# A change to a kernel

A Trainium2 kernel in Tile. Each change is traced through the code before it is run; then its result is given, and at the end why.

## The inputs

From the reference program:

~~~python
D_MODEL = 2048
BATCH = 1
SEQ = 256
DEPTH = 1
DEC_BATCH = 8
DEC_SEQ = 4
PAST_LEN = 2048
PAGE_SIZE = 128
D_MIX = D_MODEL
D_CONV = D_MIX // 2
N_CONV_HEADS = 4
D_POOL = D_MIX - D_CONV
N_POOL_GROUPS = 4
POOL_GROUP_W = D_POOL // N_POOL_GROUPS
POOL_WINDOWS = (2, 4, 8, 16)
POOL_MAX = 16
CONV_W = 31
D_FF = 4 * D_MODEL
D_IN = 2 * D_CONV + D_POOL
EPS = 1e-6
kernel_name = "hymba_style_conformer_conv_multiscale_pool_decoder_step"
_drawn_inputs = setup_inputs
def setup_inputs(seed: int = 0) -> dict:
    key = jax.random.key(seed)
    ks = jax.random.split(key, 20)
    n = jax.random.normal
    f32 = jnp.float32
    return {
        "x_prompt": n(ks[0], (BATCH, SEQ, D_MODEL), f32),
        "x_sample": n(ks[1], (DEC_BATCH, DEC_SEQ, D_MODEL), f32),
        "state_conv": 0.5 * n(ks[2], (DEPTH, DEC_BATCH, CONV_W - 1, D_CONV), f32),
        "state_pool": n(ks[3], (DEPTH, DEC_BATCH, POOL_MAX - 1, D_POOL), f32),
        "norm1_g": 1.0 + 0.02 * n(ks[4], (DEPTH, D_MODEL), f32),
        "w_in": n(ks[5], (DEPTH, D_MODEL, D_IN), f32) * D_MODEL ** -0.5,
        "b_in": 0.02 * n(ks[6], (DEPTH, D_IN), f32),
        "conv_w": n(ks[7], (DEPTH, CONV_W, D_CONV), f32) * CONV_W ** -0.5,
        "conv_b": 0.02 * n(ks[8], (DEPTH, D_CONV), f32),
        "ln_g": 1.0 + 0.02 * n(ks[9], (DEPTH, D_CONV), f32),
        "ln_b": 0.02 * n(ks[10], (DEPTH, D_CONV), f32),
        "pool_w": n(ks[11], (DEPTH, N_POOL_GROUPS, POOL_GROUP_W, POOL_GROUP_W), f32) * POOL_GROUP_W ** -0.5,
        "pool_scale": 1.0 + 0.1 * n(ks[12], (DEPTH, D_POOL), f32),
        "w_out": n(ks[13], (DEPTH, D_MIX, D_MODEL), f32) * D_MIX ** -0.5,
        "norm2_g": 1.0 + 0.02 * n(ks[14], (DEPTH, D_MODEL), f32),
        "w_ff1": n(ks[15], (DEPTH, D_MODEL, D_FF), f32) * D_MODEL ** -0.5,
        "w_ff2": n(ks[16], (DEPTH, D_FF, D_MODEL), f32) * D_FF ** -0.5,
        "norm_f": 1.0 + 0.02 * n(ks[17], (D_MODEL,), f32),
    }
def setup_inputs(seed=0):
    import zlib
    import numpy as np
    out = dict(_drawn_inputs(seed))
    spreads = {}
    factors = {'conv_b': 3.792, 'ln_g': 6.448, 'ln_b': 7.948, 'norm2_g': 3.435, 'norm_f': 2.812}
    for name, (base, spread) in spreads.items():
        noise = np.random.default_rng([zlib.crc32(name.encode()), seed]).standard_normal(out[name].shape)
        drawn = base * np.exp(spread * noise) if base else spread * noise
        out[name] = __import__('jax').numpy.asarray(drawn.astype(out[name].dtype))
    for name, factor in factors.items():
        out[name] = (out[name] * factor).astype(out[name].dtype)
    return out
~~~

## The kernel

This version passes the check below.

~~~python
import itertools
from contextlib import ExitStack, contextmanager, nullcontext
import concourse.bass as bass
import concourse.tile as tile
from concourse import mybir
from concourse._compat import with_exitstack
from concourse.masks import make_identity
F32 = mybir.dt.float32
F32R = mybir.dt.float32r
AF = mybir.ActivationFunctionType
ALU = mybir.AluOpType
AX = mybir.AxisListType
PSUM = bass.MemoryType.PSUM
P = 128
D = 2048
SEQ = 256
NB, NS = 8, 4
T = SEQ + NB * NS
TB = T // 3
DC = DP = 1024
DFF = 8192
CW = 31
CH = CW - 1
PH = 15
POOL_MAX = 16
EPS = 1e-6
KT = D // P
N8 = DC // P
WINDOWS = (2, 4, 8, 16)
FCH = 2048
US = CH + NS
UO = CH + SEQ
UL = UO + NB * US
ZS = PH + NS
ZO = PH + SEQ
ZL = ZO + NB * ZS
LATER = 1000000
GROUPS = (3, 2, 1, 0)
SEQUENCE = [(_s[0], int(_s[1])) for _s in "c0 c1 c2 c3 c4 p3 c5 p2 P3 c6 p1 P2 p0 P1 c7 P0".split()]
def weight_blocks():
    yield "pool_w", 0, (0, P)
    for kind, i in SEQUENCE:
        if kind != "P":
            cols = (i * P, DC + i * P) if kind == "c" else (2 * DC + 2 * i * P, 2 * DC + (2 * i + 1) * P)
            for r in range(0, D, 1024):
                yield "w_in", r, cols
    for r in (DC, 0):
        for c in range(0, D, 256):
            yield "w_out", r, (c, c + P)
    for ch in range(0, DFF, FCH):
        for c in range(ch, ch + FCH, 256):
            for r in range(0, D, 1024):
                yield "w_ff1", r, (c, c + P)
        for c in range(0, D, 256):
            for r in range(ch, ch + FCH, 1024):
                yield "w_ff2", r, (c, c + P)
TURN = "110100" * 4 + "01" * 6 + "1100" * 3
WAYS = {"c2": "GVGV", "c3": "GDGG", "c4": "GDGD", "p3": "GDDG", "c5": "GDGD", "c": "GGGV", "p": "GVVG", "w0": "VV", "w": "GG", "ff": "VV"}
VEC = (("norm1_g", 16), ("b_in", 24), ("conv_b", 8), ("ln_g", 8), ("ln_b", 8), ("pool_scale", 8), ("norm2_g", 16), ("norm_f", 16))
OFF, NV = {}, 0
for _k, _n in VEC:
    OFF[_k] = NV
    NV += _n
NG = VEC[0][1]
CWO = NV
NV += N8 * CW
@with_exitstack
def trunk_kernel(ctx: ExitStack, tc: tile.TileContext, io):
    nc = tc.nc
    const = ctx.enter_context(tc.tile_pool(name="const", bufs=1))
    rowp = ctx.enter_context(tc.tile_pool(name="rowp", bufs=2))
    wraw = ctx.enter_context(tc.tile_pool(name="wraw", bufs=6))
    wspl = ctx.enter_context(tc.tile_pool(name="wspl", bufs=5))
    actp = ctx.enter_context(tc.tile_pool(name="actp", bufs=8))
    tmpp = ctx.enter_context(tc.tile_pool(name="tmpp", bufs=8))
    prdp = ctx.enter_context(tc.tile_pool(name="prdp", bufs=2))
    acc = ctx.enter_context(tc.tile_pool(name="acc", bufs=2, space=PSUM))
    cvp = ctx.enter_context(tc.tile_pool(name="cvp", bufs=2, space=PSUM))
    msp = ctx.enter_context(tc.tile_pool(name="msp", bufs=1, space=PSUM))
    seen = {}
    def nm(s):
        seen[s] = seen.get(s, 0) + 1
        return f"{s}{seen[s]}"
    @contextmanager
    def later(by=LATER):
        tc.cur_priority += by
        yield
        tc.cur_priority -= by
    def row(name):
        return rowp.tile([P, T], F32, name=nm(name), tag="row")
    def rows(t):
        return t[:, 1:3, :], t[:, 0:4:3, :]
    def act2(name, **kw):
        return rows(actp.tile([P, 4, T], F32R, name=nm(name), **(kw or {"tag": "act"})))
    def tmp(name, n=T, tag="tmp", bufs=2):
        return tmpp.tile([P, n], F32, name=nm(name), tag=tag, bufs=bufs)
    def ms(name):
        return msp.tile([P, 2, 512], F32, name=nm(name), tag="ms")
    def f32(t):
        return t.bitcast(F32)
    def both(r):
        return r[:, None, :T].to_broadcast([P, 2, T])
    def windows(ap, n):
        (step, parts), (far, groups), (near, size) = ap.ap
        return bass.AP(ap.tensor, ap.offset, [[step, parts], [far, groups], [near, size - n + 1], [near, n]])
    def samples(ap, n):
        return ap.rearrange("p (b t) -> p b t", t=n)
    vec = const.tile([P, NV], F32, name="vec")
    xT = const.tile([P, KT, T], F32, name="xT")
    u_all = const.tile([P, N8, UL], F32, name="u_all")
    zp = ctx.enter_context(tc.tile_pool(name="zp", bufs=1))
    z_all = zp.tile([P, N8, ZL], F32, name="z_all", tag="z")
    def v(key, j):
        return vec[:, OFF[key] + j : OFF[key] + j + 1]
    def raw_tile():
        return wraw.tile([P, 4, 256], F32, name=nm("wr"), tag="wr")
    blocks = iter(range(5, io["w"].shape[0]))
    def load():
        src, raw = io["w"][next(blocks)], []
        for h in range(2):
            raw.append((raw_tile(), src[:, 4 * h : 4 * h + 4, :]))
            nc.sync.dma_start(*raw[-1])
        return raw
    def load_pool(g):
        raw, src = raw_tile(), io["w"][0]
        nc.sync.dma_start(raw[:, 0:2, :], src[:, 2 * g : 2 * g + 2, :])
        return raw
    raws = []
    def by_pair(t):
        return t[:].rearrange("p (i k) c -> p i k c", i=2)
    def first_weights(k, queue, blocks):
        src = io["w"][1 + k // 8 : 4 + k // 8 : 2].rearrange("b p k c -> p b k c")
        queue.dma_start(raws[k // 2][:, blocks], src[:, blocks, k % 8 : k % 8 + 2, :])
    def first_load(k):
        raws.append(by_pair(raw_tile()))
        nc.sync.dma_start(xT[:, k : k + 2, :], io["xT"][:, k : k + 2, :])
        if k:
            first_weights(k, nc.sync, slice(0, 2))
        else:
            first_weights(k, nc.scalar, slice(0, 1))
            first_weights(k, nc.sync, slice(1, 2))
    nc.sync.dma_start(vec[:, 0:NG], io["vec"][:, 0:NG])
    for k in range(0, 12, 2):
        first_load(k)
    ones = const.tile([P, P], F32, name="ones")
    nc.vector.memset(ones, 1.0 / DC)
    few = const.tile([P, 1], F32, name="few")
    def load_table(func, src):
        return nc.scalar.activation(few[: src.shape[0], :], src, func)
    load_table(AF.Sqrt, ones[:, 0:1])
    warm = ms("warm")
    for j in range(9):
        nc.tensor.matmul(warm[:, 0, 0:P], ones, ones, start=True, stop=True)
    ident = const.tile([TB, TB], F32, name="ident", padded_shape=[TB, TB + 40])
    make_identity(nc, ident)
    rcnt = const.tile([P, 2 * POOL_MAX - 3], F32, name="rcnt")
    for w in WINDOWS:
        for t in range(w - 1):
            nc.gpsimd.memset(rcnt[:, w - 2 + t : w - 1 + t], w / (t + 1))
    nc.gpsimd.memset(u_all[:, :, 0:CH], 0.0)
    means = const.tile([P, P], F32R, name="means")
    nc.vector.tensor_scalar(means, ones, DC / D, None, op0=ALU.mult)
    cst = const.tile([P, 32], F32, name="cst")
    eps, mean_d = cst[:, 0:1], cst[:, 1:2]
    nc.vector.memset(eps, EPS)
    nc.vector.memset(mean_d, 1.0 / D)
    def inverse_root(mean, root, y, out):
        nc.vector.reciprocal(y, root)
        nc.vector.scalar_tensor_tensor(out=root, in0=mean, scalar=EPS, in1=y, op0=ALU.add, op1=ALU.mult)
        nc.vector.scalar_tensor_tensor(out=root, in0=root, scalar=-0.5, in1=y, op0=ALU.mult, op1=ALU.mult)
        nc.vector.scalar_tensor_tensor(out=out, in0=root, scalar=1.5, in1=y, op0=ALU.add, op1=ALU.mult)
    def rsqrt_sums(parts, scale, after=None):
        pq = ms("pt")
        pt = pq[:, 0, :]
        for n, t in enumerate(parts):
            for j in range(3):
                last = mm(pt[:TB, j : j + 1], t[:, j * TB : (j + 1) * TB], ones[:, 0:1], start=n + j == 0, stop=n == len(parts) - 1 and j == 2)
        st = const.tile([TB, 12], F32, name=nm("st"))
        s = [st[:, 3 * j : 3 * j + 3] for j in range(4)]
        nc.vector.tensor_scalar(s[0], pt[:TB, 0:3], scale * DC, EPS, op0=ALU.mult, op1=ALU.add)
        nc.scalar.activation(s[1], s[0], AF.Sqrt)
        if after is not None:
            load_table(after, s[1][:, 0:1])
        nc.vector.reciprocal(s[2], s[1])
        nc.vector.tensor_tensor(s[3], s[2], s[2], op=ALU.mult)
        nc.vector.scalar_tensor_tensor(out=s[3], in0=s[3], scalar=-0.5, in1=s[0], op0=ALU.mult, op1=ALU.mult)
        nc.vector.scalar_tensor_tensor(out=s[2], in0=s[3], scalar=1.5, in1=s[2], op0=ALU.add, op1=ALU.mult)
        return s[2], pq[:, 1, :T], last
    def spread(sums):
        s, pr, _ = sums
        for j in range(3):
            last = mm(pr[:, j * TB : (j + 1) * TB], s[:, j : j + 1].to_broadcast([TB, P]), ident, start=j == 0, stop=j == 2)
        return pr, last
    turns = {}
    def split_part(raw, src, hi, lo, way):
        nc.scalar.copy(hi, raw)
        if way == "D":
            nc.scalar.activation(lo, f32(hi), AF.Copy, scale=-1.0)
            nc.gpsimd.dma_start(lo, src, accum_op=ALU.add)
        elif way == "V":
            nc.vector.tensor_tensor(lo, raw, f32(hi), op=ALU.subtract)
        else:
            for j in range(0, raw.shape[1], 2):
                nc.gpsimd.tensor_tensor(lo[:, j : j + 2, :], raw[:, j : j + 2, :], f32(hi[:, j : j + 2, :]), op=ALU.subtract)
    def spl():
        return [wspl.tile([P, 4, 256], F32R, name=nm("w" + part), tag="w" + part) for part in ("hi", "lo")]
    def columns(hi, lo, k, m):
        return hi[:, k, m * P : (m + 1) * P], lo[:, k, m * P : (m + 1) * P]
    def split(halves, stage="ff"):
        parts = []
        for raw, src in halves:
            turns[stage] = turns.get(stage, -1) + 1
            parts.append(spl())
            ways = WAYS.get(stage) or WAYS[stage[0]]
            split_part(raw, src, *parts[-1], ways[turns[stage] % len(ways)])
        return lambda k, m: columns(*parts[k // 4], k % 4, m)
    chain = []
    def mm(*args, **kw):
        with tc.issue_after(chain[-1]) if chain else nullcontext():
            last = nc.tensor.matmul(*args, **kw)
        if chain:
            chain[0] = last.ins
        return last
    def gemm(banks, rhs, m_outer=False, between={}, classes="", by_part=False):
        n = len(rhs)
        gets = ready.pop(0)
        todo, begins = [], {}
        if by_part:
            for k in range(0, n, 2):
                sets = [range(len(banks))] if k else [range(2), range(2, len(banks))]
                for last, ms_ in enumerate(sets, 1 - len(sets)):
                    for part, (w, x) in enumerate(((0, 0), (1, 0), (0, 1))):
                        if last == 0:
                            begins[len(todo)] = (k, None, k + 1)[part]
                        todo += [(k + (1 - d if x else d), m, w, x) for m in ms_ for d in range(2)]
        else:
            pairs = [(k, m) for k in range(0, n, 2) for m in range(len(banks))]
            if m_outer:
                pairs.sort(key=lambda km: km[1])
            for k, m in pairs:
                if m == 0:
                    begins[len(todo)] = k
                todo += [(k + d, m, w, x) for d, w, x in ((0, 0, 0), (1, 0, 0), (0, 1, 0), (1, 1, 0), (1, 0, 1), (0, 0, 1))]
        head = todo[: len(classes)]
        for j, c in enumerate(classes):
            todo[j] = next(p for p in head if (p[0] + p[3]) % 2 == int(c))
            head.remove(todo[j])
        ends = {m: [f(j for j, p in enumerate(todo) if p[1] == m) for f in (min, max)] for m in range(len(banks))}
        ahead = None
        for j, (k, m, w, x) in enumerate(todo):
            if begins.get(j) in between:
                ahead = between[begins[j]]()
            with tc.issue_after(ahead.ins) if ahead is not None and not chain else nullcontext():
                last = mm(banks[m][:, :T], gets[k // 8](k % 8, m)[w], rhs[k][x], start=j == ends[m][0], stop=j == ends[m][1])
        ready.extend(itertools.islice(weights, 1))
        return last.ins
    def bank2():
        return acc.tile([P, 2, 512], F32, name=nm("ac"), tag="ac")
    def each(bk):
        return [bk[:, m, :] for m in range(2)]
    def halves(x2):
        return [(x2[0][:, m, :], x2[1][:, m, :]) for m in range(2)]
    hx, firsts = [], []
    def first_split(k0):
        firsts.append([by_pair(t) for t in spl()])
        raw, hi, lo = raws[k0 // 2], *firsts[k0 // 2]
        blocks = [slice(i, i + 1) for i in range(2)] if k0 < 4 else [slice(0, 2)]
        hx.extend(halves(act2("hx")))
        nc.scalar.copy(hi[:, blocks[0]], raw[:, blocks[0]])
        for k in range(k0, k0 + 2):
            if k == 0:
                nc.vector.tensor_scalar(hx[k][0], xT[:, k, :], v("norm1_g", k), None, op0=ALU.mult)
            else:
                nc.scalar.activation(hx[k][0], xT[:, k, :], AF.Copy, scale=v("norm1_g", k))
        for b in blocks[1:]:
            nc.scalar.copy(hi[:, b], raw[:, b])
        for b in blocks:
            nc.vector.tensor_tensor(lo[:, b], raw[:, b], f32(hi[:, b]), op=ALU.subtract)
        for k in (k0 + 1, k0):
            hh, hl = hx[k]
            nc.vector.scalar_tensor_tensor(out=hl, in0=xT[:, k, :], scalar=v("norm1_g", k), in1=f32(hh), op0=ALU.mult, op1=ALU.subtract)
    for k in range(0, KT, 2):
        if k >= 12:
            first_load(k)
        first_split(k)
    nc.sync.dma_start(vec[:, NG:NV], io["vec"][:, NG:NV])
    korder = [2 * g + m for g in GROUPS for m in range(2)]
    def pool_weights(g):
        raw, (hi, lo) = load_pool(g), spl()
        split_part(raw[:, 0:2, :], None, hi[:, 0:2, :], lo[:, 0:2, :], "V")
        return lambda k, m: columns(hi, lo, k, m)
    def weight_groups():
        yield [lambda k, m, h=h: [t[:, m // 2, k % 2, m % 2 * P : (m % 2 + 1) * P] for t in firsts[4 * h + k // 2]] for h in range(2)]
        for kind, i in SEQUENCE[2:]:
            yield [pool_weights(i)] if kind == "P" else [split(load(), f"{kind}{i}") for _ in range(2)]
        for j in range(8):
            get = split(load(), f"w{j}")
            yield [lambda k, m, get=get: get(korder[k], m)]
        for _ in range(8):
            yield [split(load())]
        for _ in range(2 * DFF // 256):
            yield [split(load()) for _ in range(2)]
    weights = weight_groups()
    ready = [next(weights)]
    scratch = z_all[:].rearrange("p k t -> p (k t)")[:, 0 : 5 * 2 * T].rearrange("p (n k t) -> p n k t", n=5, t=T)
    tot = [scratch[:, 0], scratch[:, 1]]
    def squares():
        nc.scalar.copy(scratch[:, :, :, 0:1], f32(firsts[2][0])[:, 1, 1, 0:10].rearrange("p (n k t) -> p n k t", n=5, t=1))
        for q in range(8):
            xq = xT[:, 2 * q : 2 * q + 2, :]
            a = q // 4
            dst = scratch[:, 2 + q % 3] if q % 4 else tot[a]
            nc.scalar.activation(dst, xq, AF.Square)
            if q % 4:
                nc.vector.tensor_tensor(tot[a], tot[a], dst, op=ALU.add)
        nc.vector.tensor_tensor(tot[0], tot[0], tot[1], op=ALU.add)
        nc.vector.tensor_tensor(tot[0][:, 0, :], tot[0][:, 0, :], tot[0][:, 1, :], op=ALU.add)
        return [tot[0][:, 0, :]]
    rb = row("rb")
    cs, pcs = [], []
    sum_c = tmpp.tile([P, 2, T], F32, name="sum_c", tag="ag2", bufs=2)
    def history(i):
        nc.sync.dma_start(u_all[:, i, UO:UL], io["hist_c"][:, i, :])
    def conv_products(i, **kw):
        history(i)
        banks = each(bank2())
        gemm(banks, hx, **kw)
        return banks
    def conv_pair(i, banks):
        up = u_all[:, i, 0:UO]
        us = samples(u_all[:, i, UO:UL], US)
        ta, gate = [b[:, :T] for b in banks]
        for b in (gate, ta):
            nc.vector.tensor_tensor(b, b, rb, op=ALU.mult)
        tg = tmpp.tile([P, 2, T], F32, name=nm("tg"), tag="ag", bufs=2)[:, 0, :]
        nc.scalar.activation(tg, gate, AF.Sigmoid, bias=v("b_in", 8 + i))
        for out, a, b in ((up[:, CH:UO], ta[:, :SEQ], tg[:, :SEQ]), (us[:, :, CH:US], samples(ta[:, SEQ:T], NS), samples(tg[:, SEQ:T], NS))):
            nc.vector.scalar_tensor_tensor(out=out, in0=a, scalar=v("b_in", i), in1=b, op0=ALU.add, op1=ALU.mult)
        if i % 2 == 0:
            cs.append(actp.tile([P, 2, T], F32, name=nm("c"), tag="c", bufs=4))
        c = cs[i // 2][:, i % 2, :]
        with later():
            if i % 2 == 0:
                pcs.append(cvp.tile([P, 2, SEQ], F32, name=nm("pc"), tag="cv"))
            pc = pcs[i // 2][:, i % 2, :]
            cwv = vec[:, CWO + i * CW : CWO + (i + 1) * CW]
            nc.scalar.activation(pc, up[:, 0:SEQ], AF.Identity, bias=v("conv_b", i), scale=cwv[:, 0:1])
            for w in range(1, CW):
                dst = pc if w < CW - 1 else c[:, 0:SEQ]
                nc.vector.scalar_tensor_tensor(out=dst, in0=up[:, w : w + SEQ], scalar=cwv[:, w : w + 1], in1=pc, op0=ALU.mult, op1=ALU.add)
            prd = prdp.tile([P, NB, NS, CW + 1], F32, name=nm("prd"), tag="prd")
            nc.scalar.activation(prd[:, :, :, CW], ones[:, 0 : NB * NS].rearrange("p (b t) -> p b t", t=NS), AF.Identity, bias=v("conv_b", i), scale=0.0)
            nc.gpsimd.tensor_tensor(prd[:, :, :, 0:CW], windows(us, CW), cwv[:, None, None, :].to_broadcast([P, NB, NS, CW]), op=ALU.mult)
            cso = c[:, SEQ:T]
            nc.vector.tensor_reduce(samples(cso, NS), prd, axis=AX.X, op=ALU.add)
            if i % 2 and 1 < i < N8 - 1:
                for m in range(2):
                    nc.gpsimd.tensor_tensor(sum_c[:, m, :], (cs[0] if i == 3 else sum_c)[:, m, :], cs[i // 2][:, m, :], op=ALU.add)
            if i == N8 - 2:
                for part in (sum_c[:, 1, :], c):
                    nc.gpsimd.tensor_tensor(sum_c[:, 0, :], sum_c[:, 0, :], part, op=ALU.add)
    dd = {}
    def pool_group(g):
        nc.sync.dma_start(z_all[:, 2 * g : 2 * g + 2, ZO:ZL], io["hist_p"][:, 2 * g : 2 * g + 2, :])
        bk = bank2()
        gemm(each(bk), hx)
        z = z_all[:, 2 * g : 2 * g + 2, :]
        tz = tmpp.tile([P, 2, T], F32, name=nm("tz"), tag="ag", bufs=2)
        nc.vector.tensor_tensor(tz, bk[:, :, :T], both(rb), op=ALU.mult)
        for m in range(2):
            b_in = v("b_in", 16 + 2 * g + m)
            nc.scalar.activation(z[:, m, PH:ZO], tz[:, m, 0:SEQ], AF.Identity, bias=b_in)
            nc.scalar.activation(samples(z[:, m, ZO:ZL], ZS)[:, :, PH:ZS], samples(tz[:, m, SEQ:T], NS), AF.Identity, bias=b_in)
        s, w = z, 1
        while w < WINDOWS[g]:
            s2 = tmpp.tile([P, 2, ZL], F32, name=nm("s"), tag="s", bufs=2)
            for m in range(2):
                nc.gpsimd.tensor_tensor(s2[:, m, 2 * w - 1 :], s[:, m, 2 * w - 1 :], s[:, m, w - 1 : ZL - w], op=ALU.add)
            s, w = s2, 2 * w
        d = tmpp.tile([P, 2, T], F32, name=nm("d"), tag="ag2", bufs=2)
        first_sums = s[:, :, PH : PH + w - 1]
        nc.gpsimd.tensor_tensor(first_sums, first_sums, rcnt[:, None, w - 2 : 2 * w - 3].to_broadcast([P, 2, w - 1]), op=ALU.mult)
        nc.vector.scalar_tensor_tensor(out=d[:, :, 0:SEQ], in0=s[:, :, PH:ZO], scalar=1.0 / w, in1=z[:, :, PH:ZO], op0=ALU.mult, op1=ALU.subtract)
        news = [x[:, :, ZO:ZL].rearrange("p m (b t) -> p m b t", t=ZS)[:, :, :, PH:] for x in (s, z)]
        nc.gpsimd.tensor_scalar(news[0], news[0], 1.0 / w, None, op0=ALU.mult)
        nc.gpsimd.tensor_tensor(d[:, :, SEQ:T].rearrange("p m (b t) -> p m b t", t=NS), news[0], news[1], op=ALU.subtract)
        dh, dl = act2("dx", tag="p", bufs=4)
        nc.scalar.copy(dh, d)
        nc.vector.tensor_tensor(dl, d, f32(dh), op=ALU.subtract)
        dd[g] = dh, dl
    mixp = {}
    def pool_products(g):
        bk = ms("pp")
        gemm(each(bk), halves(dd[g]))
        for m, (mh, ml) in enumerate(halves(dd[g])):
            i = 2 * g + m
            nc.scalar.activation(mh, bk[:, m, :T], AF.Copy, scale=v("pool_scale", i))
            nc.vector.scalar_tensor_tensor(out=ml, in0=bk[:, m, :T], scalar=v("pool_scale", i), in1=f32(mh), op0=ALU.mult, op1=ALU.subtract)
            mixp[i] = (mh, ml)
    for i in range(2):
        history(i)
    diag = []
    pair0 = each(bank2())
    pair1 = [cvp.tile([P, 512], F32, name=nm("ac"), tag="cv") for m in range(2)]
    def first_sums():
        diag.append(rsqrt_sums(squares(), 1.0 / D, AF.Sigmoid))
        return diag[0][2]
    def first_rows():
        pr, last = spread(diag[0])
        nc.scalar.copy(rb, pr)
        return last
    chain.append(gemm(pair0 + pair1, hx, between={15: first_sums}, classes="01" * 18 + TURN, by_part=True))
    third = conv_products(2, between={2: first_rows}, classes="01" * 9 + TURN)
    nc.gpsimd.memset(z_all[:, :, 0:PH], 0.0)
    conv_pair(0, pair0)
    conv_pair(1, pair1)
    conv_pair(2, third)
    for kind, i in SEQUENCE[3:]:
        if (kind, i) == ("P", 1):
            chain.clear()
        if kind == "c":
            conv_pair(i, conv_products(i, classes=TURN if i == 5 else ""))
        elif kind == "p":
            pool_group(i)
        else:
            pool_products(i)
    load_table(AF.Sqrt, f32(mixp[1][0])[:, 0:1])
    with later(2 * LATER):
        nc.sync.dma_start(io["u_out"], u_all[:, :, UO - CH : UL])
        nc.sync.dma_start(io["z_out"], z_all[:, :, ZO - PH : ZL])
    norm = {}
    def ln_mean():
        norm["mean"] = ms("pmean")[:, 0, :T]
        mm(norm["mean"], ones, sum_c[:, 0, :], start=True, stop=False)
        return mm(norm["mean"], ones, cs[-1][:, 1, :], start=False, stop=True)
    def ln_sums():
        ssc = None
        for c in cs:
            nc.vector.tensor_tensor(c, c, norm["mean"][:, None, :].to_broadcast([P, 2, T]), op=ALU.subtract)
            q = tmpp.tile([P, 2, T], F32, name=nm("q2"), tag="ag" if ssc is None else "ag2", bufs=2)
            nc.scalar.activation(q, c, AF.Square)
            if ssc is None:
                ssc = q
            else:
                nc.vector.tensor_tensor(ssc, ssc, q, op=ALU.add)
        nc.vector.tensor_tensor(ssc[:, 0, :], ssc[:, 0, :], ssc[:, 1, :], op=ALU.add)
        norm["sums"] = rsqrt_sums([ssc[:, 0, :]], 1.0 / DC, AF.Silu)
        return norm["sums"][2]
    def ln_rows():
        norm["rows"], last = spread(norm["sums"])
        return last
    BETWEEN = {5: {4: ln_mean}, 6: {6: ln_sums}, 7: {2: ln_rows}}
    behind = nullcontext()
    for g in range(8):
        bk = bank2()
        with behind:
            last = gemm(each(bk), [mixp[k] for k in korder], between=BETWEEN.get(g, {}), classes=TURN if g == 2 else "")
        behind = tc.issue_after(last) if g > 3 else nullcontext()
        x2 = xT[:, 2 * g : 2 * g + 2, :]
        nc.vector.tensor_tensor(x2, x2, bk[:, :, :T], op=ALU.add)
    mixc = []
    for j, c in enumerate(cs):
        n = tmpp.tile([P, 2, T], F32, name=nm("n"), tag="ag", bufs=2)
        nc.vector.tensor_tensor(n, c, norm["rows"][:, None, :].to_broadcast([P, 2, T]), op=ALU.mult)
        for m in range(2):
            i = 2 * j + m
            nc.scalar.activation(n[:, m, :], n[:, m, :], AF.Silu, bias=v("ln_b", i), scale=v("ln_g", i))
        mh, ml = act2("mx")
        nc.scalar.copy(mh, n)
        nc.vector.tensor_tensor(ml, n, f32(mh), op=ALU.subtract)
        mixc += halves((mh, ml))
    x1 = []
    ss2 = row("ss2")
    last = None
    for g in range(8):
        bk = bank2()
        last = gemm(each(bk), mixc, classes=TURN if g == 2 else "")
        x2 = xT[:, 2 * g : 2 * g + 2, :]
        nc.vector.tensor_tensor(x2, x2, bk[:, :, :T], op=ALU.add)
        if g < 4:
            a2 = halves(act2("ax", tag="p", bufs=4))
        elif g < 6:
            if g == 4:
                ax45 = zp.tile([P, N8 * ZL], F32R, name="ax45", tag="z")
                ax45 = ax45[:, 32 : 32 + 8 * T].rearrange("p (g r t) -> p g r t", g=2, r=4)
            a2 = halves(rows(ax45[:, g - 4]))
        else:
            a2 = []
            for m in range(2):
                t2 = actp.tile([P, 2, T], F32R, name=nm("ax"), tag="c", bufs=4)
                a2.append((t2[:, 1 - m, :], t2[:, m, :]))
        for m, (ah, al) in enumerate(a2):
            k = 2 * g + m
            xk = xT[:, k, :]
            nc.scalar.activation(ah, xk, AF.Copy, scale=v("norm2_g", k))
            nc.vector.scalar_tensor_tensor(out=al, in0=xk, scalar=v("norm2_g", k), in1=f32(ah), op0=ALU.mult, op1=ALU.subtract)
            x1.append((ah, al))
            if k == 0:
                nc.scalar.activation(ss2, xk, AF.Square)
            else:
                q2 = tmp("q")
                nc.scalar.activation(q2, xk, AF.Square)
                nc.gpsimd.tensor_tensor(ss2, ss2, q2, op=ALU.add)
    rows2 = []
    def second_rows():
        hl = actp.tile([P, 4, T], F32R, name="hl", tag="act")
        hi, lo = hl[:, 1, :], hl[:, 0, :]
        nc.scalar.copy(hi, ss2)
        nc.vector.tensor_tensor(lo, ss2, f32(hi), op=ALU.subtract)
        bk, r2 = ms("mean2"), row("r2")
        mean, root = bk[:, 0, :T], bk[:, 1, :T]
        mm(mean, means, hi, start=True, stop=False)
        last = mm(mean, means, lo, start=False, stop=True)
        nc.scalar.activation(root, mean, AF.Sqrt, bias=eps)
        inverse_root(mean, root, r2, r2)
        rows2.append(r2)
        return last
    for ch in range(DFF // FCH):
        fx, done = [], []
        for g in range(FCH // 256):
            bk = bank2()
            gemm(each(bk), x1, between={2: second_rows} if ch == 0 and g == 1 else {}, classes="01" * 6 + TURN if ch == 0 and g == 1 else "")
            if ch == 0 and g == 2:
                chain.clear()
            done.append(bk)
            if ch or g:
                for bk in done:
                    t = tmpp.tile([P, 2, T], F32, name=nm("t"), tag="ag", bufs=2)
                    nc.vector.scalar_tensor_tensor(out=t, in0=bk[:, :, :T], scalar=0.0, in1=both(rows2[0]), op0=ALU.max, op1=ALU.mult)
                    f = tmpp.tile([P, 2, T], F32, name=nm("f"), tag="ag2", bufs=2)
                    nc.scalar.activation(f, t, AF.Square)
                    fh, fl = act2("fx")
                    nc.scalar.copy(fh, f)
                    nc.vector.tensor_tensor(fl, f, f32(fh), op=ALU.subtract)
                    fx += halves((fh, fl))
                done = []
        last = ch == DFF // FCH - 1
        for g in range(8):
            bk = bank2()
            banks = each(bk)
            if last and g == 7:
                banks[1] = bank2()[:, 1, :]
            gemm(banks, fx, m_outer=last and g == 7)
            for m in range(2):
                k = 2 * g + m
                xk = xT[:, k, :]
                if last:
                    nc.vector.tensor_tensor(xk, xk, banks[m][:, :T], op=ALU.add)
                    if k == 0:
                        ssf = row("ssf")
                        nc.scalar.activation(ssf, xk, AF.Square)
                    else:
                        qf = tmp("q")
                        nc.scalar.activation(qf, xk, AF.Square)
                        if k < KT - 1:
                            nc.vector.tensor_tensor(ssf, ssf, qf, op=ALU.add)
                    nc.scalar.activation(xk, xk, AF.Copy, scale=v("norm_f", k))
                elif m:
                    x2 = xT[:, 2 * g : 2 * g + 2, :]
                    nc.vector.tensor_tensor(x2, x2, bk[:, :, :T], op=ALU.add)
    ends, again = ms("ends"), cvp.tile([P, 512], F32, name="again", tag="cv")[:, :T]
    sums_f, rows_f = ends[:TB, 0, 0:3], ends[:, 1, :T]
    idle = cvp.tile([P, 512], F32, name="idle", tag="cv")
    for n, (part, busy) in enumerate(((ssf, 3), (qf, 4))):
        for j in range(3):
            last = nc.tensor.matmul(sums_f[:, j : j + 1], part[:, j * TB : (j + 1) * TB], mean_d[:, 0:1], start=n + j == 0, stop=n == 1 and j == 2)
        with tc.issue_after(last.ins):
            for j in range(busy):
                nc.tensor.matmul(idle[:, 0:P], ones, ones, start=True, stop=True)
    root, first, s_f = [cst[:TB, 2 + 3 * j : 5 + 3 * j] for j in range(3)]
    nc.scalar.activation(root, sums_f, AF.Sqrt, bias=eps[:TB, :])
    inverse_root(sums_f, root, first, s_f)
    for spread_f in (rows_f, again):
        for j in range(3):
            nc.tensor.matmul(spread_f[:, j * TB : (j + 1) * TB], s_f[:, j : j + 1].to_broadcast([TB, P]), ident, start=j == 0, stop=j == 2)
    rf = row("rf")
    queues = (nc.sync, nc.scalar)
    def finish(eng, r, pieces):
        for j, (k0, n) in enumerate(pieces):
            xk = xT[:, k0 : k0 + n, :]
            eng.tensor_tensor(xk, xk, r[:, None, :].to_broadcast([P, n, T]), op=ALU.mult)
            queues[j % 2].dma_start(io["yT"][:, k0 : k0 + n, :], xk)
    finish(nc.vector, rows_f, ((0, 1), (1, 1), (2, 2), (4, 2), (6, 3), (9, 3)))
    nc.scalar.copy(rf, again)
    finish(nc.gpsimd, rf, [(k, 1) for k in range(12, KT)])
def kernel(**inputs):
    import numpy as np
    import concourse.bacc as _bacc
    import concourse.tile as _tile
    from concourse import mybir as _mybir
    from concourse.bass_utils import run_bass_kernel_spmd as _run
    a = {k: np.asarray(x) for k, x in inputs.items()}
    def cols(x):
        return x.reshape(-1, P).T
    def history(x, room):
        h = x.shape[1]
        x = np.pad(x, ((0, 0), (0, NS), (0, 0))).reshape(NB, room, N8, P)
        return x.transpose(3, 2, 0, 1).reshape(P, N8, NB * room)
    def block(name, row, cols):
        w = a[name].reshape(-1, a[name].shape[-1])[row : row + 1024]
        w = np.concatenate([w[:, c : c + P] for c in cols], axis=1)
        return w.reshape(8, P, 256).transpose(1, 0, 2)
    conv_w = a["conv_w"][0].reshape(CW, N8, P).transpose(2, 1, 0).reshape(P, N8 * CW)
    x = np.concatenate([a["x_prompt"].reshape(SEQ, D), a["x_sample"].reshape(NB * NS, D)])
    arrays = {
        "vec": np.concatenate([cols(a[k].reshape(-1)) for k, _ in VEC] + [conv_w], axis=1),
        "xT": x.T.reshape(KT, P, T).transpose(1, 0, 2),
        "hist_c": history(a["state_conv"][0], US),
        "hist_p": history(a["state_pool"][0], ZS),
        "w": np.stack([block(*b) for b in weight_blocks()]),
    }
    arrays = {f"in_{k}": np.ascontiguousarray(x) for k, x in arrays.items()}
    outs = {"yT": (P, KT, T), "u_out": (P, N8, UL - UO + CH), "z_out": (P, N8, ZL - ZO + PH)}
    nc = _bacc.Bacc("TRN2", target_bir_lowering=False, num_devices=1)
    io = {k[3:]: nc.dram_tensor(k, x.shape, _mybir.dt.from_np(x.dtype), kind="ExternalInput").ap() for k, x in arrays.items()}
    for k, shape in outs.items():
        io[k] = nc.dram_tensor(f"out_{k}", shape, F32, kind="ExternalOutput").ap()
    with _tile.TileContext(nc, schedule_with_timeline_sim=True) as tc:
        trunk_kernel(tc, io)
    r = _run(nc, [arrays], core_ids=[0]).results[0]
    y = r["out_yT"].transpose(1, 0, 2).reshape(D, T).T
    def state(x, h):
        x = x.transpose(2, 1, 0).reshape(-1, N8 * P)
        return x[None, None, :h], x[h:].reshape(1, NB, h + NS, N8 * P)[:, :, NS:]
    cp, cs = state(r["out_u_out"], CH)
    pp, ps = state(r["out_z_out"], PH)
    return tuple(np.ascontiguousarray(o) for o in (y[:SEQ].reshape(1, SEQ, D), y[SEQ:].reshape(NB, NS, D), cp, pp, cs, ps))
~~~

## The check

Each version is built for the chip and then run in the instruction-level simulator with its race detector on. The run must end, and the outputs must be finite and agree with the reference within bounds. A version can fail by a data race, a semaphore race, a deadlock, NaN or inf, wrong values, a read of memory that it has not written, or a refusal by the build. The simulator fills memory that was never written with NaN and refuses most reads of bytes that still belong to an earlier tile. Tile gives a tile its slot at its first write; tiles of one tag take their slots in the order in which the code first writes them, while other ready work may be reordered; a deadlock over slots is found when the kernel is built.

## Change 1, to the kernel above

~~~diff
--- before.py
+++ after.py
@@ -35,6 +35,7 @@
 ZO = PH + SEQ
 ZL = ZO + NB * ZS
 LATER = 1000000
+HALVES = (slice(0, T // 2), slice(T // 2, T))
 GROUPS = (3, 2, 1, 0)
 SEQUENCE = [(_s[0], int(_s[1])) for _s in "c0 c1 c2 c3 c4 p3 c5 p2 P3 c6 p1 P2 p0 P1 c7 P0".split()]
 def weight_blocks():
@@ -160,15 +161,15 @@
     nc.gpsimd.memset(u_all[:, :, 0:CH], 0.0)
     means = const.tile([P, P], F32R, name="means")
     nc.vector.tensor_scalar(means, ones, DC / D, None, op0=ALU.mult)
-    cst = const.tile([P, 32], F32, name="cst")
-    eps, mean_d = cst[:, 0:1], cst[:, 1:2]
+    eps = const.tile([P, 1], F32, name="eps")
     nc.vector.memset(eps, EPS)
+    mean_d = const.tile([P, P], F32, name="mean_d")
     nc.vector.memset(mean_d, 1.0 / D)
-    def inverse_root(mean, root, y, out):
-        nc.vector.reciprocal(y, root)
-        nc.vector.scalar_tensor_tensor(out=root, in0=mean, scalar=EPS, in1=y, op0=ALU.add, op1=ALU.mult)
-        nc.vector.scalar_tensor_tensor(out=root, in0=root, scalar=-0.5, in1=y, op0=ALU.mult, op1=ALU.mult)
-        nc.vector.scalar_tensor_tensor(out=out, in0=root, scalar=1.5, in1=y, op0=ALU.add, op1=ALU.mult)
+    def inverse_root(mean, half, y):
+        nc.scalar.activation(y, mean, AF.Abs_reciprocal_sqrt, bias=eps)
+        nc.vector.scalar_tensor_tensor(out=half, in0=y, scalar=-0.5, in1=y, op0=ALU.mult, op1=ALU.mult)
+        nc.vector.scalar_tensor_tensor(out=half, in0=mean, scalar=EPS, in1=half, op0=ALU.add, op1=ALU.mult)
+        nc.vector.scalar_tensor_tensor(out=y, in0=half, scalar=1.5, in1=y, op0=ALU.add, op1=ALU.mult)
     def rsqrt_sums(parts, scale, after=None):
         pq = ms("pt")
         pt = pq[:, 0, :]
@@ -511,8 +512,7 @@
         mean, root = bk[:, 0, :T], bk[:, 1, :T]
         mm(mean, means, hi, start=True, stop=False)
         last = mm(mean, means, lo, start=False, stop=True)
-        nc.scalar.activation(root, mean, AF.Sqrt, bias=eps)
-        inverse_root(mean, root, r2, r2)
+        inverse_root(mean, root, r2)
         rows2.append(r2)
         return last
     for ch in range(DFF // FCH):
@@ -544,7 +544,13 @@
             for m in range(2):
                 k = 2 * g + m
                 xk = xT[:, k, :]
-                if last:
+                if last and k == KT - 1:
+                    qf = tmp("q")
+                    for h in HALVES:
+                        nc.vector.tensor_tensor(xk[:, h], xk[:, h], banks[m][:, h], op=ALU.add)
+                    for h in HALVES:
+                        nc.scalar.activation(qf[:, h], xk[:, h], AF.Square)
+                elif last:
                     nc.vector.tensor_tensor(xk, xk, banks[m][:, :T], op=ALU.add)
                     if k == 0:
                         ssf = row("ssf")
@@ -552,37 +558,27 @@
                     else:
                         qf = tmp("q")
                         nc.scalar.activation(qf, xk, AF.Square)
-                        if k < KT - 1:
-                            nc.vector.tensor_tensor(ssf, ssf, qf, op=ALU.add)
+                        nc.vector.tensor_tensor(ssf, ssf, qf, op=ALU.add)
                     nc.scalar.activation(xk, xk, AF.Copy, scale=v("norm_f", k))
                 elif m:
                     x2 = xT[:, 2 * g : 2 * g + 2, :]
                     nc.vector.tensor_tensor(x2, x2, bk[:, :, :T], op=ALU.add)
-    ends, again = ms("ends"), cvp.tile([P, 512], F32, name="again", tag="cv")[:, :T]
-    sums_f, rows_f = ends[:TB, 0, 0:3], ends[:, 1, :T]
-    idle = cvp.tile([P, 512], F32, name="idle", tag="cv")
-    for n, (part, busy) in enumerate(((ssf, 3), (qf, 4))):
-        for j in range(3):
-            last = nc.tensor.matmul(sums_f[:, j : j + 1], part[:, j * TB : (j + 1) * TB], mean_d[:, 0:1], start=n + j == 0, stop=n == 1 and j == 2)
-        with tc.issue_after(last.ins):
-            for j in range(busy):
-                nc.tensor.matmul(idle[:, 0:P], ones, ones, start=True, stop=True)
-    root, first, s_f = [cst[:TB, 2 + 3 * j : 5 + 3 * j] for j in range(3)]
-    nc.scalar.activation(root, sums_f, AF.Sqrt, bias=eps[:TB, :])
-    inverse_root(sums_f, root, first, s_f)
-    for spread_f in (rows_f, again):
-        for j in range(3):
-            nc.tensor.matmul(spread_f[:, j * TB : (j + 1) * TB], s_f[:, j : j + 1].to_broadcast([TB, P]), ident, start=j == 0, stop=j == 2)
-    rf = row("rf")
+    ends, rf, step = ms("ends"), row("rf"), tmp("step")
+    for n, h in enumerate(HALVES):
+        total = ends[:, n, h]
+        for part in (ssf, qf):
+            nc.tensor.matmul(total, mean_d, part[:, h], start=part is ssf, stop=part is qf)
+    for n, h in enumerate(HALVES):
+        inverse_root(ends[:, n, h], step[:, h], rf[:, h])
+    nc.scalar.activation(xT[:, KT - 1, :], xT[:, KT - 1, :], AF.Copy, scale=v("norm_f", KT - 1))
     queues = (nc.sync, nc.scalar)
-    def finish(eng, r, pieces):
+    def finish(eng, pieces):
         for j, (k0, n) in enumerate(pieces):
             xk = xT[:, k0 : k0 + n, :]
-            eng.tensor_tensor(xk, xk, r[:, None, :].to_broadcast([P, n, T]), op=ALU.mult)
+            eng.tensor_tensor(xk, xk, rf[:, None, :].to_broadcast([P, n, T]), op=ALU.mult)
             queues[j % 2].dma_start(io["yT"][:, k0 : k0 + n, :], xk)
-    finish(nc.vector, rows_f, ((0, 1), (1, 1), (2, 2), (4, 2), (6, 3), (9, 3)))
-    nc.scalar.copy(rf, again)
-    finish(nc.gpsimd, rf, [(k, 1) for k in range(12, KT)])
+    finish(nc.vector, ((0, 1), (1, 1), (2, 1), (3, 1), (4, 2), (6, 3), (9, 3)))
+    finish(nc.gpsimd, [(k, 1) for k in range(12, KT)])
 def kernel(**inputs):
     import numpy as np
     import concourse.bacc as _bacc
~~~

### Trace

1. Hunks in order.
(a) `HALVES` adds two column ranges, 0:144 and 144:288.
(b) `cst` [P, 32] goes. `eps` becomes its own [P, 1] const tile and `mean_d` a [P, P] const tile. `inverse_root(mean, half, y)` now starts with a ScalarE `AF.Abs_reciprocal_sqrt` and three VectorE `scalar_tensor_tensor`.
(c) `second_rows` drops its Sqrt and calls `inverse_root(mean, root, r2)`.
(d) The last tile, k = 15, gets its own branch with halved add and Square.
(e) The tail drops `again`, `idle`, `sums_f` and the spread matmuls. It uses `ends` (tag "ms"), `rf` (tag "row") and `step` (tag "tmp"), two halves in two banks.
(f) `finish` loses its `r` argument and changes its pieces.

2. Space, since const grows, in bytes per partition with each tile rounded to 32.
Const before: vec 352·4 = 1408, xT 18432, u_all 17856, ones 512, few 32, ident 544, rcnt 128, means 512, cst 128, two st tiles 128, together 39680.
Others: rowp 2304, wraw 24576, wspl 40960, actp 36864 + 18432 + 9216 = 64512, tmpp 2304 + 4608 + 4608 + 6784 = 18304, prdp 8192, zp 13536.
The total is 212064. The change takes away 128 and adds 32 + 512, giving 212480. Usable space is about 208 KiB (about 212,800), so about 300 bytes remain and it fits.

3. Are the new constants written before use? `nc.vector.memset(eps, EPS)` and `nc.vector.memset(mean_d, 1.0 / D)` both stand in the setup. The old `eps[:TB, :]` and `mean_d[:, 0:1]` uses are gone with the removed tail. No name is left dangling: `sums_f`, `rows_f`, `again` and `idle` have no later reader.

4. Algebra of `inverse_root`. y = 1/sqrt(mean + eps); half = -0.5·y·y; half = (mean + EPS)·half = -0.5·a·y²; y = (half + 1.5)·y. That is a correct Newton step, so a table error in the first guess is squared away. The Trainium skill's ScalarE page warns about `Rsqrt` and `Reciprocal`. It does not name `Abs_reciprocal_sqrt`, so whether the builder accepts that member is not settled by the printed lines.

5. Operand memories at call site one, `second_rows`. The unchanged line is `mean, root = bk[:, 0, :T], bk[:, 1, :T]` with `bk = ms("mean2")`, and `ms` draws from `msp`, a PSUM pool. So `mean` is PSUM bank 0 and `half` is PSUM bank 1 of the same tile, while `r2` is an SBUF row. The instructions are:
- the activation reads PSUM `mean` and writes SBUF r2, one PSUM input;
- `out=half, in0=y, in1=y` reads SBUF twice and writes fp32 PSUM, legal;
- `out=half, in0=mean, scalar=EPS, in1=half` has in0 in PSUM and in1 in PSUM;
- `out=y, in0=half, in1=y` has one PSUM input.

6. Is the third instruction legal? The Trainium skill's PSUM page states that a VectorE instruction may take at most one tensor input from PSUM, and that given two, the chip reads the second as zeros without an error. Neither of its exceptions applies: `mean` and `half` are both [128, 288] tensors, not pointer scalars, and this is no MATCH pair.
Did the removed body do the same? Its lines were `in0=mean, in1=y` and `in0=root, in1=y`, with y = r2 in SBUF, so each had one PSUM input. The combination is new.
Elsewhere every VectorE operation pairs one PSUM tensor with an SBUF one: `in0=a` with `tg`, `pc` with `up`, `x2` with `bk`, `c` with `norm["mean"]`.

7. Effect if built and run as the chip does: in1 reads as zero, half = (mean + EPS)·0 = 0, then y = 1.5·y. r2 is 1.5 times too large. FFN values are `max(bk, 0)·r2` squared, so the FFN branch scales by 2.25 and y comes out wrong. If the builder checks operand memories, it refuses this line at trace time instead. Either way the operand breaks a hardware rule.

8. Call site two, the tail: `inverse_root(ends[:, n, h], step[:, h], rf[:, h])`. `step` is `tmp("step")`, SBUF, and `rf` is SBUF, so each instruction has one PSUM input, `ends`. This site is legal.

9. Tail sums. For n = 0, `total` is bank 0, columns 0:144; for n = 1, bank 1, columns 144:288. Each has a start on `ssf` and a stop on `qf`, so one group per bank. `mean_d` all 1/2048 as lhsT puts the mean on all 128 partitions. `ssf` holds k = 0..14 and `qf` k = 15, so every square is counted once.

10. Slots. Tag "tmp" has two: `qf` for k = 15 holds one, and `step` takes the one of k = 14, free after its add into `ssf`. Tag "row": the order rb, ss2, r2, ssf, rf is unchanged, and rf waits for r2's last FFN reader, which precedes it. No cycle arises. Removing `again` and `idle` only frees cvp slots.

11. The last tile's order. Half adds, then Squares, then the `norm_f` Copy after `inverse_root`, then GpSimd multiplies. All touch tracked tiles, and the Copy follows the Squares on ScalarE with a tracked dependency. The pieces 0, 1, 2, 3, 4–5, 6–8, 9–11 and 12–15 cover all 16. GpSimd reads only SBUF `rf` and `xT`.

12. Weighing. Space, slots, sums and tail order hold. The fault is `in0=mean, scalar=EPS, in1=half` in `second_rows`, with both tensors in PSUM, present on every schedule. A builder check on operands would meet it first, before any value is computed; without one, r2 turns wrong. The forecast is a refusal by the build, wrong values the next likeliest, with some room for a simulator that enforces neither.

Verdict before the run: the build refuses it (chance of passing: 25 in 100).

### Result

The version was refused by the build.

~~~text
AssertionError: scalar_tensor_tensor: in0 and in1 cannot both be in PSUM; an instruction reads at most one non-scalar input from PSUM (copy one to SBUF first)
  line 522, in trunk_kernel: gemm(each(bk), x1, between={2: second_rows} if ch == 0 and g == 1 else {}, classes="01" * 6 + TURN if ch == 0 and g == 1 else "")
  line 253, in gemm: ahead = between[begins[j]]()
  line 515, in second_rows: inverse_root(mean, root, r2)
  line 171, in inverse_root: nc.vector.scalar_tensor_tensor(out=half, in0=mean, scalar=EPS, in1=half, op0=ALU.add, op1=ALU.mult)
~~~

## Trying a fix

Step 6 found this fault. The message's in0 is `mean`, bank 0 of `ms("mean2")`, and its in1 is `half`, which the line-515 call binds to `root`, bank 1. The scratch must lie in SBUF, as `step` does in the tail; line 171 can then stay.

~~~diff
--- before.py
+++ after.py
@@ -510,5 +510,5 @@
         nc.vector.tensor_tensor(lo, ss2, f32(hi), op=ALU.subtract)
         bk, r2 = ms("mean2"), row("r2")
-        mean, root = bk[:, 0, :T], bk[:, 1, :T]
+        mean, root = bk[:, 0, :T], tmp("root")
         mm(mean, means, hi, start=True, stop=False)
         last = mm(mean, means, lo, start=False, stop=True)
~~~

With `root` in SBUF, each VectorE instruction of `inverse_root` reads at most one PSUM tensor. Tag "tmp" keeps its two slots, so 212480 bytes stay. The new tile waits for the square of k = 14, whose add into `ss2` precedes `second_rows` anyway; no cycle forms. What the refusal hid remains the main risk: the simulator's `AF.Abs_reciprocal_sqrt` and the halved tail. Chance of passing: 86 in 100.

The patched version passed the check.

The run confirms that the build accepts `inverse_root` with `tmp("root")` and that both call sites pass, `AF.Abs_reciprocal_sqrt` and the halved tail included; the patched version was not run on a chip. The patch cures the fault by moving the scratch to SBUF. It takes back no line of the change. It leaves bank 1 of `mean2` unused and adds a wait for a "tmp" slot.

## Why change 1 failed

The deciding rule is in the message, and the Trainium skill's PSUM page gives the same limit for VectorE: at most one non-scalar input from PSUM.

Before the change `root` lay in the same PSUM tile as `mean`. It was protected because each `scalar_tensor_tensor` there took `in1=y`, and `y` was the SBUF row `r2`, so the two never met as inputs of one instruction.

The trace in hindsight. The forecast was right. Step 6 decided it, resting on step 5's placement of `half` in PSUM bank 1.

Two statements need correction. Step 6 says "every VectorE operation pairs one PSUM tensor with an SBUF one": many have no PSUM input, for instance `nc.vector.tensor_tensor(lo, raw, f32(hi), op=ALU.subtract)`. Step 8 says "each instruction has one PSUM input": of the four, only the activation and the line with `in0=mean` read `ends`; the other two read SBUF alone. The site is legal all the same.

Step 2's total of 212480 bytes recounts correctly, and the patched version keeps it. Step 7's wrong values were not run.

Step 4 left `AF.Abs_reciprocal_sqrt` open; the patched version keeps it and passes the check. No second fault showed.

To carry over. When a helper's arguments change role, list for each call site the memory of every tensor input of every instruction inside it, since a scratch view in PSUM that was safe beside an SBUF operand fails once it is read together with another PSUM tensor.
